# Transformer trunk: gated recurrence, sparse attention, dense and expert feed-forward layers

A Trainium2 kernel in raw Bass, and a series of changes to it. Each change is traced through the code, then its result is given.

The kernel runs a recurrent mixer, a dense feed-forward layer, a compressed-block attention and a top-2-of-8 expert layer over 256 tokens, with one hand-written instruction stream per engine and named semaphores as the only order between streams. In the expert layer the Pool queue scatters token rows to `x_rows` by `m_idx`, loads 128 rows per expert into `m_xg`, stores results to `y_rows` and gathers them back. The Tensor engine transposes `m_xg` into PSUM bank 7 in two halves with `turn_x`, and the Scalar and Vector engines split each half into `x_hi` and the remainder `x_lo`. Weight parts arrive through `raw`, are split into `w_hi` and `w_lo`, and feed three-term products whose down sums collect in banks 5 and 6. One pass covers ranks 0 to 127 of every expert, and a second pass runs only under `most > P`.

## The inputs

The reference program's inputs, by name, type and shape:

~~~text
x: float32 [1, 256, 1024]
norm_mix: float32 [2, 1024]
norm_ffn: float32 [2, 1024]
hgrn_w_in: float32 [1, 1024, 4096]
hgrn_w_out: float32 [1, 1024, 1024]
hgrn_g_norm: float32 [1, 128]
hgrn_lb_logits: float32 [1, 1024]
kv_norm: float32 [1024]
kv_w: float32 [1024, 1536]
cmp_pos_k: float32 [32, 64]
cmp_w1_k: float32 [2048, 256]
cmp_w2_k: float32 [256, 64]
cmp_pos_v: float32 [32, 64]
cmp_w1_v: float32 [2048, 256]
cmp_w2_v: float32 [256, 64]
k_norm: float32 [3, 64]
nsa_w_in: float32 [1, 1024, 1072]
nsa_w_out: float32 [1, 1024, 1024]
nsa_q_norm: float32 [1, 64]
ffn_w_gu: float32 [1, 1024, 5632]
ffn_w_down: float32 [1, 2816, 1024]
moe_router: float32 [1, 1024, 8]
moe_w_gu: float32 [1, 8, 1024, 7168]
moe_w_down: float32 [1, 8, 3584, 1024]
~~~

## The kernel

This version passes the check below. Parts that the changes do not touch are left out, as marked.

~~~python
from contextlib import ExitStack
import concourse.bass as bass
import numpy as np
from concourse import mybir
F32 = mybir.dt.float32
F32R = mybir.dt.float32r
BF16 = mybir.dt.bfloat16
U8 = mybir.dt.uint8
I32 = mybir.dt.int32
ALU = mybir.AluOpType
ACT = mybir.ActivationFunctionType
AX = mybir.AxisListType
P = 128
T, D = 256, 1024
TB, KD = T // P, D // P
NH_A, DH_A = 8, 128
NH, NG, GRP, DH = 16, 4, 4, 64
DA = DH + 2
FF, FFE, NE = 2816, 3584, 8
CB, CS, NCMP, CH = 32, 16, 15, 256
EPS, TINY, NEG = 1e-6, 1e-30, -1e30
SLOTS = 7
ARENA = 16384
ITEM = 4096
N_HGRN_IN, N_HGRN_OUT, N_GU, N_DOWN, N_KV, N_CMP, N_Q, N_OUT = 8, 2, 11, 6, 3, 2, 2, 2
I_HOUT = N_HGRN_IN
I_GU = I_HOUT + N_HGRN_OUT
I_DOWN = I_GU + N_GU
I_KV = I_DOWN + N_DOWN
I_CMP = I_KV + N_KV
I_Q = I_CMP + N_CMP
I_OUT = I_Q + N_Q
I_MOE = I_OUT + N_OUT
HALF, RAWS, PARTS = ITEM // 2, 7, 3
NCH = FFE // 512
PER_E = 3 * NCH
HALVES = 2 * PER_E
QUART, F_PARTS = ITEM // 4, 3
N_QUART = 4 * N_GU + FF // P
ROWS = 2 * P
C_ID, C_IOTA, C_TRI = 0, 128, 256
C_QPOS = 384
C_KPOS = C_QPOS + TB * NH * 2
C_CMASK = C_KPOS + TB * 2
C_CPOS = C_CMASK + TB * 32
C_TIE = C_CPOS + 2
C_HALF = C_TIE + 64
C_EBASE = C_HALF + 8
C_ONE = C_EBASE + TB * NE
C_ALL = C_ONE + 1
LEVELS = [0, 1, 2, 4, 8, 16, 32, 64, 128]
MLEV = 8
G_MIX0, G_MIX1, G_FFN0, G_FFN1, G_KV, G_HG = 0, 8, 16, 24, 32, 40
R_GAIN = 41
GQ, GK = 0, 1
def constants():
# ... lines 57 to 77 left out
    f[:, C_EBASE:C_EBASE + TB * NE] = np.tile(np.arange(NE), TB)
# ... lines 79 to 87 left out
class Steps:
    def __init__(self, eng, sem):
        self.eng, self.sem, self.n, self.loop = eng, sem, 0, None
    def __call__(self, ins):
        self.n += 1
        ins.then_inc(self.sem, 1)
        self.eng.wait_ge(self.sem, self.n if self.loop is None else self.loop + self.n)
def trunk(nc, x, norm_mix, norm_ffn, hgrn_w_in, hgrn_w_out, hgrn_g_norm, kv_norm, kv_w,
          cmp_pos_k, cmp_w1_k, cmp_w2_k, cmp_pos_v, cmp_w1_v, cmp_w2_v, k_norm,
          nsa_w_in, nsa_w_out, nsa_q_norm, ffn_w_gu, ffn_w_down, moe_router, moe_w_gu, moe_w_down,
          const_f32, const_masks, out):
    with ExitStack() as ctx:
        def sb(name, shape, dt=F32):
            return ctx.enter_context(nc.sbuf_tensor(name, shape, dt))
        def sem(name):
            return ctx.enter_context(nc.semaphore(name))
# ... lines 104 to 118 left out
        bank = ctx.enter_context(nc.psum_tensor("bank", [P, 8, 512], F32))
        class Area:
            def __init__(self, at=0):
                self.at = at
            def __call__(self, *dims):
                n = int(np.prod(dims))
                v = arena[:, self.at:self.at + n]
                self.at += n
                assert self.at <= ARENA, self.at
                if len(dims) == 1:
                    return v
                names = "abcd"[:len(dims)]
                kw = {names[i]: dims[i] for i in range(1, len(dims))}
                return v.rearrange(f"p ({' '.join(names)}) -> p {' '.join(names)}", **kw)
        def over(name, shape, at):
            return nc.alloc_sbuf_tensor_at(name, shape, F32R, offset=at)
# ... lines 135 to 145 left out
        A = Area()
# ... lines 147 to 155 left out
        A = Area(2 * N_GU * T)
        f_sl = A(4, 256)
        f_hm = A(2, TB, 256)
        A = Area()
# ... lines 160 to 168 left out
        U = A.at
# ... lines 170 to 180 left out
        A = Area(U)
# ... lines 182 to 186 left out
        A = Area()
        m_sel, m_cnt, m_lg = A(TB, NE), A(TB, NE), A(TB, NE)
        m_cmp, m_cmp2 = A(TB, NE, NE), A(TB, NE, NE)
        m_one, m_two, m_pick = A(2, TB, NE), A(2, TB, NE), A(2, TB)
        m_wt = A(2, TB)
        m_wr = A(KD, NE)
        m_sl = A(2, 512)
        m_h = A(2, 512)
        m_y = A(D)
        flag = sb("flag", [P, 1], I32)
        m_idx = sb("m_idx", [P, 2 * TB], I32)
        m_xg = xs[:, 0, :]
        m_got = ring[:, 3:5, 0:2 * D].rearrange("p b (j n) -> p b j n", j=2)
        b_zero = arena[:, U + 4096:U + 4096 + 512]
        x_rows = nc.dram_tensor("x_rows", [(NE + 1) * ROWS, D], F32, kind="Internal").ap()
        y_rows = nc.dram_tensor("y_rows", [NE * ROWS, D], F32, kind="Internal").ap()
# ... lines 203 to 230 left out
            sem(n) for n in ("s_ps", "max_ready", "p_ready", "pT_ps", "pT_ready", "av_ps", "av_taken"))
        bo_ps, bo_dve, bo_act = sem("bo_ps"), sem("bo_dve"), sem("bo_act")
        lg_ps, lg_shift, lg_exp, sel_ready, rank_ps, route_ready = (
            sem(n) for n in ("lg_ps", "lg_shift", "lg_exp", "sel_ready", "rank_ps", "route_ready"))
        raw_full = [sem(f"raw_full{n}") for n in range(RAWS)]
        hi_ready, lo_ready, w_free = sem("hi_ready"), sem("lo_ready"), sem("w_free")
        zero_made, x_zero, idx_ready, x_put, x_full, x_ps, x_hi_ok, x_lo_ok = (
            sem(n) for n in ("zero_made", "x_zero", "idx_ready", "x_put", "x_full", "x_ps", "x_hi_ok", "x_lo_ok"))
        e_sl, e_h, e_hT_ps, t_hi_ok, t_lo_ok, y_ready, y_out = (
            sem(n) for n in ("e_sl", "e_h", "e_hT_ps", "t_hi_ok", "t_lo_ok", "y_ready", "y_out"))
        y_got = [sem(f"y_got{tb}") for tb in range(TB)]
        out_done = sem("out_done")
        dve_step, act_step, pool_step, dve_loop = sem("dve_step"), sem("act_step"), sem("pool_step"), sem("dve_loop")
        init_ok, masks_ok = sem("init_ok"), sem("masks_ok")
        S_SS, S_MS, S_RS = 0, 8, 16
        S_O = 32
        S_K = 96
        S_Q = 160
        S_C = 272
        S_CM = 288
        S_A = 400
        S_L = 440
        block = ctx.enter_context(nc.Block())
        def slot(i):
            return ring[:, i % SLOTS, :]
        def halves(v, m):
            return v.rearrange("p n t -> p (n t)").rearrange("p (b w m) -> p b w m", w=2, m=m)
        def full(i):
            return 32 * (i // SLOTS + 1)
        def quarter_used(d):
            n, a = divmod(d, 4)
            if n < N_GU:
                return (gu_ps, 2 * n + 2) if a == 3 else (q_used, 3 * n + a + 1)
            return q_used, 3 * N_GU + d - 4 * N_GU + 1
        def quarter(d):
            s, a = (I_GU + d // 4) % SLOTS, slice(QUART * (d % 4), QUART * (d % 4) + QUART)
            return ring[:, s, a], ring_lo[s][:, a]
        def left(i):
            if i < I_HOUT:
                return proj_ready, 2 * i + 2
            if i < I_GU:
                return res_ps, 2 * (i - I_HOUT) + 2
            if i < I_DOWN:
                return gu_ps, 2 * (i - I_GU) + 2
            if i < I_KV - 1:
                return quarter_used(4 * (i - I_GU) + 3)
            if i < I_KV:
                return res_ps, 8
            if i < I_CMP:
                return kv_ps, 2 * (i - I_KV) + 2
            if i < I_Q:
                return hid_ps, 2
            if i < I_OUT:
                return q_ps, 2 * (i - I_Q) + 2
            return res_ps, 8 + 2 * (i - I_OUT) + 2
        def gu_item(c, half):
            return half if c == 0 else 3 * c - 1 + half
        def down_item(c):
            return 3 * c + 4 if c < NCH - 1 else PER_E - 1
        expert_items = sorted([(gu_item(c, g), "gate up".split()[g], c) for c in range(NCH) for g in range(2)]
                              + [(down_item(c), "down", c) for c in range(NCH)])
        def used(s, E):
            return w_free, E * HALVES + (s + 1 + PARTS)
        def part_of(s, w):
            return w[s % PARTS][:, :].rearrange("p (k c) -> p k c", c=D if expert_items[s // 2][1] == "down" else 512)
        def split_part(eng, s, E):
            if s >= HALVES:
                s, E = s - HALVES, E + 1
            eng.wait_ge(w_free, E * HALVES + (s + 1))
            eng.wait_ge(raw_full[s % RAWS], E * (16 * HALVES // RAWS) + 16 * (s // RAWS + 1))
            return s, E
        @block.sync
        def _(sp):
            sp.dma_start(h[:, 0, :], x[0, 0:P, :]).then_inc(x_in, 16)
            sp.dma_start(h[:, 1, :], x[0, P:T, :]).then_inc(x_in, 16)
            g = arena[:, 0:128]
            for k, (w, r) in enumerate(((norm_mix, G_MIX0), (norm_ffn, G_FFN0))):
                sp.dma_start(g[r:r + 16, :], w.rearrange("l (k p) -> (l k) p", p=P)).then_inc(gain_in, 16)
            sp.dma_start(g[G_KV:G_KV + 8, :], kv_norm.rearrange("(k p) -> k p", p=P)).then_inc(gain_in, 16)
            sp.dma_start(g[G_HG:G_HG + 1, :], hgrn_g_norm).then_inc(gain_in, 16)
            sp.dma_start(arena[GQ:GQ + 1, 128:128 + DH], nsa_q_norm).then_inc(gain_in, 16)
            sp.dma_start(arena[GK:GK + 3, 128:128 + DH], k_norm).then_inc(gain_in, 16)
            i = 0
            def load(parts):
                nonlocal i
                if i >= SLOTS:
                    sp.wait_ge(*left(i - SLOTS))
                for dst, src in parts:
                    sp.dma_start(dst, src).then_inc(slot_full[i % SLOTS], 16)
                i += 1
            def columns(w, c0):
                dst = slot(i).rearrange("p (k c) -> p k c", k=KD)
                src = w[:, c0:c0 + 512].rearrange("(k p) c -> p k c", p=P)
                return [(dst[:, 4 * a:4 * a + 4, :], src[:, 4 * a:4 * a + 4, :]) for a in range(2)]
# ... lines 325 to 351 left out
            def halves_of(e, E, first, last):
                for s in range(first, last):
                    (_, kind, c), a = expert_items[s // 2], s % 2
                    if not (isinstance(E, int) and HALVES * E + s < RAWS):
                        sp.wait_ge(lo_ready, E * HALVES + (s - RAWS + 1))
                    if kind == "down":
                        src = moe_w_down[0, bass.ds(e, 1), c * 512 + a * 256:c * 512 + (a + 1) * 256, :]
                    else:
                        c0 = (kind == "up") * FFE + c * 512
                        src = moe_w_gu[0, bass.ds(e, 1), 512 * a:512 * a + 512, c0:c0 + 512]
                    src = src.rearrange("o (k p) c -> p (o k) c", p=P)
                    dst = raw[:, s % RAWS, :].rearrange("p (k c) -> p k c", c=D if kind == "down" else 512)
                    sp.dma_start(dst, src).then_inc(raw_full[s % RAWS], 16)
            def all_experts(first, E0):
                halves_of(0, E0, first, RAWS)
                with sp.Fori(0, NE - 1) as e:
                    halves_of(e, e + E0, RAWS, HALVES)
                    halves_of(e + 1, e + (E0 + 1), 0, RAWS)
                halves_of(NE - 1, E0 + NE - 1, RAWS, HALVES)
                halves_of(0, E0 + NE, 0, PARTS - 1)
            sp.wait_ge(zero_made, 1)
            for a in range(2):
                sp.dma_start(x_rows.rearrange("(n p) c -> p n c", p=P)[:, 0:2 * NE + 1, 512 * a:512 * a + 512],
                             b_zero.unsqueeze(1).broadcast_to([P, 2 * NE + 1, 512])).then_inc(x_zero, 16)
                sp.dma_start(y_rows.rearrange("(n q p) c -> q p n c", q=2, p=P)[1, :, :, 512 * a:512 * a + 512],
                             b_zero.unsqueeze(1).broadcast_to([P, NE, 512])).then_inc(x_zero, 16)
            sp.wait_ge(*left(I_Q))
            all_experts(0, 0)
            sp.wait_ge(route_ready, 3)
            most = sp.value_load(flag[0:1, 0:1], min_val=0, max_val=T)
            with sp.If(most > P):
                all_experts(PARTS - 1, NE)
        @block.gpsimd
        def _(pool):
# ... lines 386 to 390 left out
            def inverse_rms(sums, n, width, got, count, told):
                pool.wait_ge(got, count)
                mean = small[:, sums + n:sums + 2 * n]
                step(pool.tensor_scalar(mean, small[:, sums:sums + n], 1.0 / width, EPS, ALU.mult, ALU.add))
                pool.tensor_tensor(small[:, sums + 2 * n:sums + 3 * n], mean,
                                   cf[:, C_HALF:C_HALF + n], ALU.pow).then_inc(told, 1)
            def norm(i):
                for tb in range(TB):
                    inverse_rms(S_SS + 3 * (2 * i + tb), 1, D, ss_ready, 2 * i + tb + 1, rs_ready)
# ... lines 400 to 410 left out
            norm(2)
            pool.memset(b_zero, 0.0).then_inc(zero_made, 1)
            pool.wait_ge(zero_made, 1)
            pool.dma_start(x_rows[(2 * NE + 1) * P:, :].rearrange("p (a c) -> p a c", a=2),
                           b_zero.unsqueeze(1).broadcast_to([P, 2, 512])).then_inc(y_out, 16)
            for j in range(4):
                inverse_rms(S_K + 12 * j, 4, DH, kv_ss, j + 1, kv_rs)
# ... lines 418 to 420 left out
            norm(3)
            def rows(block, e, q):
                return block[bass.ds(e * ROWS + q * P, P), :]
            def all_experts(E0, q):
                if q:
                    pool.wait_ge(x_ps, 2 * (E0 + 1))
                    pool.dma_start(m_xg, rows(x_rows, 0, q)).then_inc(x_full, 16)
                with pool.Fori(0, NE) as e:
                    E = e + E0
                    pool.wait_ge(x_ps, E * 2 + (2 * q + 2))
                    pool.dma_start(m_xg, rows(x_rows, e + 1, q)).then_inc(x_full, 16)
                    pool.wait_ge(y_ready, E + 2)
                    pool.dma_start(rows(y_rows, e, q), m_y).then_inc(y_out, 16)
                pool.wait_ge(y_out, 16 * (E0 + NE + 1))
            pool.wait_ge(x_zero, 64)
            pool.wait_ge(y_out, 16)
            pool.wait_ge(idx_ready, 1)
            pool.wait_ge(xs_ready, 8)
            for j in range(2):
                for tb in range(TB):
                    n = TB * j + tb
                    pool.indirect_dma_start(x_rows, bass.IndirectOffsetOnAxis(m_idx[:, n:n + 1], 0),
                                            xs[:, tb, :], None).then_inc(x_put, 16)
            pool.wait_ge(x_put, 64)
            pool.dma_start(m_xg, rows(x_rows, 0, 0)).then_inc(x_full, 16)
            pool.wait_ge(route_ready, 3)
            most = pool.value_load(flag[0:1, 0:1], min_val=0, max_val=T)
            all_experts(0, 0)
            with pool.If(most > P):
                all_experts(NE, 1)
            pool.wait_ge(lo_ready, NE * HALVES + PARTS - 1)
            for tb in range(TB):
                for j in range(2):
                    n = TB * j + tb
                    pool.indirect_dma_start(m_got[:, tb, j, :], None, y_rows,
                                            bass.IndirectOffsetOnAxis(m_idx[:, n:n + 1], 0)).then_inc(y_got[tb], 16)
        @block.scalar
        def _(act):
            step = Steps(act, act_step)
            def norm(i, h_count):
                for tb in range(TB):
                    if i == 0:
                        act.wait_ge(x_in, 32)
                    else:
                        act.wait_ge(h_ready, h_count[tb])
                    act.activation(xs[:, tb, :], h[:, tb, :], ACT.Square,
                                   accum_out=small[:, S_SS + 3 * (2 * i + tb):S_SS + 3 * (2 * i + tb) + 1]
                                   ).then_inc(ss_ready, 1)
            def transposed(i, g0):
                for b in (1, 3):
                    act.wait_ge(xT_ps, 4 * i + b + 1)
                    for k in (2 * b, 2 * b + 1):
                        last = act.activation(xT[:, k, :], bank[:, b, 256 * (k % 2):256 * (k % 2) + 256],
                                              ACT.Copy, scale=gain[:, g0 + k:g0 + k + 1])
                last.then_inc(xT_act, 1)
# ... lines 476 to 494 left out
            for n in range(9):
# ... lines 496 to 509 left out
                if n < 8:
                    act.wait_ge(proj_ready, 9 + n)
                    it, tb = divmod(n % 4, 2)
                    dst = (a_v if n < 4 else a_sg)[:, tb, 512 * it:512 * it + 512]
                    act.activation(dst, bank[:, n % 4, :], ACT.Copy).then_inc(qv_taken, 1)
            act.wait_ge(qv_taken, 12)
            act.activation(a_sg[:, :, :], a_sg[:, :, :], ACT.Silu).then_inc(sg_ready, 1)
# ... lines 517 to 527 left out
            def round_to(n):
                for d in range(quarters[0], min(n, N_QUART)):
                    act.wait_ge(slot_full[(I_GU + d // 4) % SLOTS], full(I_GU + d // 4))
                    if d >= F_PARTS:
                        act.wait_ge(*quarter_used(d - F_PARTS))
                    act.activation(f_whi[d % F_PARTS][:, :], quarter(d)[0], ACT.Copy).then_inc(q_hi, 1)
                quarters[0] = n
            round_to(F_PARTS)
            norm(1, (3, 4))
            act.wait_ge(xT_ps, 8)
            for k in range(KD):
                act.activation(f_xhi[:, k, :], bank[:, k // 2, 256 * (k % 2):256 * (k % 2) + 256],
                               ACT.Copy, scale=gain[:, G_FFN0 + k:G_FFN0 + k + 1]).then_inc(f_x_ok, 1)
            for n in range(N_GU + 1):
                round_to(min(4 * n + 6, 4 * N_GU + F_PARTS))
# ... lines 543 to 548 left out
                if n:
                    act.wait_ge(hT_ps, n)
                    act.activation(f_hhi[:, 2 * n - 2:2 * n, :].rearrange("p b t -> p (b t)"), bank[:, 4 + (n - 1) % 2, :],
                                   ACT.Copy).then_inc(f_h_ok, 1)
            round_to(N_QUART)
            norm(2, (6, 8))
# ... lines 555 to 560 left out
            for j in range(6):
                it, tb = divmod(j, 2)
                act.wait_ge(kv_ps, j + 1)
                if it == 0:
                    act.activation(b_raw[:, tb, 0:512].rearrange("p (g v d) -> p v g d", v=2, g=NG),
                                   bank[:, j % 4, :].rearrange("p (v g d) -> p v g d", v=2, g=NG),
                                   ACT.Copy).then_inc(kv_raw, 1)
                else:
                    if j > 2:
# ... lines 570 to 604 left out
            for b in (1, 3):
                act.wait_ge(bo_ps, b + 1)
                for k in (2 * b, 2 * b + 1):
                    last = act.activation(xT[:, k, :], bank[:, b, 256 * (k % 2):256 * (k % 2) + 256], ACT.Copy)
            last.then_inc(bo_act, 1)
            act.wait_ge(o_added, 16)
# ... lines 611 to 615 left out
            splits = [0]
            def split_to(n, E):
                for s0 in range(splits[0], n):
                    s, E1 = split_part(act, s0, E)
                    act.activation(w_hi[s % PARTS][:, :], raw[:, s % RAWS, :], ACT.Copy).then_inc(hi_ready, 1)
                splits[0] = n
            def gathered(half, G):
                act.wait_ge(x_ps, G * 2 + (half + 1))
                for k in range(4 * half, 4 * half + 4):
                    last = act.activation(x_hi[:, k, :], bank[:, 7, P * (k % 4):P * (k % 4) + P], ACT.Copy,
                                          scale=gain[:, G_FFN1 + k:G_FFN1 + k + 1])
                last.then_inc(x_hi_ok, 1)
            def hidden(c, E):
                act.wait_ge(e_hT_ps, E * NCH + (c + 1))
                act.activation(t_hi[:, c % 2, :, :], bank[:, 4, :], ACT.Copy).then_inc(t_hi_ok, 1)
            def expert(e, E, q):
                for c in range(NCH):
                    s = 2 * gu_item(c, 0) + 1
                    split_to(s + PARTS, E)
                    act.wait_ge(*used(s, E))
                    if c >= 2:
                        act.wait_ge(e_h, E * NCH + (c - 1))
                    act.activation(m_sl[:, c % 2, :], bank[:, 2 * (c % 2), :], ACT.Silu).then_inc(e_sl, 1)
                    if c:
                        hidden(c - 1, E)
                split_to(2 * gu_item(NCH - 1, 1) + 1 + PARTS, E)
                gathered(0, E + (1 + q))
                split_to(2 * down_item(NCH - 2) + PARTS, E)
                hidden(NCH - 1, E)
                gathered(1, E + (1 + q))
                split_to(HALVES - 1 + PARTS, E)
                act.wait_ge(*used(HALVES - 1, E))
                act.wait_ge(y_out, E * 16 + 16)
                act.activation(m_y[:, :], bank[:, 5:7, :].rearrange("p b n -> p (b n)"), ACT.Copy).then_inc(y_ready, 1)
                splits[0] = PARTS - 1
            def all_experts(E0, q):
                gathered(0, E0 + q)
                gathered(1, E0 + q)
                with act.Fori(0, NE) as e:
                    expert(e, e + E0, q)
            split_to(PARTS - 1, 0)
            all_experts(0, 0)
            act.wait_ge(route_ready, 3)
            most = act.value_load(flag[0:1, 0:1], min_val=0, max_val=T)
# ... lines 660 to 666 left out
        def _(dve):
            step = Steps(dve, dve_step)
            dve.wait_ge(const_in, 32)
            def norm(i):
                for tb in range(TB):
                    dve.wait_ge(rs_ready, 2 * i + tb + 1)
                    dve.tensor_scalar(xs[:, tb, :], h[:, tb, :],
                                      small[:, S_SS + 3 * (2 * i + tb) + 2:S_SS + 3 * (2 * i + tb) + 3],
                                      None, ALU.mult).then_inc(xs_ready, 1)
            def transposed(i, g0, dst=xT, banks=(0, 2), told=xT_dve):
                for b in banks:
                    dve.wait_ge(xT_ps, 4 * i + b + 1)
                    for k in (2 * b, 2 * b + 1):
                        last = dve.tensor_scalar(dst[:, k, :], bank[:, b, 256 * (k % 2):256 * (k % 2) + 256],
                                                 gain[:, g0 + k:g0 + k + 1], None, ALU.mult)
                last.then_inc(told, 1)
            norm(0)
# ... lines 684 to 756 left out
            def rest_to(n):
                for d in range(quarters[0], min(n, N_QUART)):
                    dve.wait_ge(q_hi, d + 1)
                    dve.tensor_tensor(quarter(d)[1], quarter(d)[0], f_whi[d % F_PARTS][:, :].bitcast(F32),
                                      ALU.subtract).then_inc(q_lo, 1)
                quarters[0] = n
            rest_to(F_PARTS)
            def residual(first, order, b0=0):
                for j, (tb, half) in enumerate(order):
                    dve.wait_ge(res_ps, first + j + 1)
                    dst = h[:, tb, 512 * half:512 * half + 512]
                    dve.tensor_tensor(dst, dst, bank[:, b0 + j, :], ALU.add).then_inc(h_ready, 1)
# ... lines 769 to 797 left out
            def normed(j, n, width, job_sem, ss, rs, st, src, dst, told, pos):
                dve.wait_ge(job_sem, j + 1)
                dve.tensor_reduce(small[:, st:st + n], b_sq[:, 0:n * width].rearrange("p (n d) -> p n d", n=n),
                                  AX.X, ALU.add).then_inc(ss, 1)
                dve.wait_ge(rs, j + 1)
                dve.tensor_tensor(dst[:, :, 0:DH], src.rearrange("p (n d) -> p n d", n=n),
                                  small[:, st + 2 * n:st + 3 * n].unsqueeze(2).broadcast_to([P, n, DH]), ALU.mult)
                dve.tensor_copy(dst[:, :, DH:DA], pos).then_inc(told, 1)
# ... lines 806 to 813 left out
            for j in range(4):
                br, tb = divmod(j, 2)
                dve.wait_ge(kT_ps, j + 1)
                dve.tensor_scalar(b_kT[0:DA, br, :, P * tb:P * tb + P],
                                  bank[0:DA, 4 + j, :].rearrange("p (g t) -> p g t", g=NG),
                                  gnar[0:DA, GK + 1 + br:GK + 2 + br], None, ALU.mult).then_inc(kT_ready, 1)
            for tb in range(TB):
                dve.wait_ge(cT_ps, tb + 1)
# ... lines 822 to 847 left out
            dve.wait_ge(kcT_ps, 1)
            dve.tensor_scalar(b_kc[0:DA, :], bank[0:DA, 5, 0:P], gnar[0:DA, GK:GK + 1], None,
                              ALU.mult).then_inc(kcT_ready, 1)
            for tb in range(TB):
                dve.wait_ge(gate_exp, tb + 1)
                step(dve.tensor_scalar(b_gate[:, tb, :], b_gate[:, tb, :], 1.0, None, ALU.add))
                step(dve.reciprocal(b_gate[:, tb, :], b_gate[:, tb, :]))
            for j in range(5):
# ... lines 856 to 864 left out
                if j:
                    it, tb = divmod(j - 1, 2)
                    for a in range(2):
                        dve.wait_ge(qT_ps, 2 * (j - 1) + a + 1)
                        hh = 8 * it + 4 * a
                        dve.tensor_scalar(b_qT[0:DA, hh:hh + 4, P * tb:P * tb + P],
                                          bank[0:DA, 4 + (2 * (j - 1) + a) % 4, :].rearrange("p (n t) -> p n t", n=4),
                                          gnar[0:DA, GQ:GQ + 1], None, ALU.mult).then_inc(qT_ready, 1)
            for tb in range(TB):
                st = S_CM + 48 * tb
                cp = b_cp
                if tb == 0:
                    dve.wait_ge(x_zero, 64)
                    dve.wait_ge(y_out, 16)
                dve.wait_ge(cs_ps, tb + 1)
                if tb:
                    dve.wait_ge(cpT_ps, tb)
                step(dve.tensor_tensor(cp, bank[:, tb, :].rearrange("p (n c) -> p n c", n=NH),
                                       cf[:, C_CMASK + 32 * tb:C_CMASK + 32 * tb + 32].unsqueeze(1)
                                       .broadcast_to([P, NH, 32]), ALU.add))
                step(dve.tensor_reduce(small[:, st:st + 16], cp, AX.X, ALU.max))
                step(dve.tensor_scalar(small[:, st:st + 16], small[:, st:st + 16], NEG / 10, None, ALU.max))
                dve.tensor_tensor(cp, cp, small[:, st:st + 16].unsqueeze(2).broadcast_to([P, NH, 32]),
                                  ALU.subtract).then_inc(cs_shift, 1)
                dve.wait_ge(cs_exp, tb + 1)
                step(dve.tensor_reduce(small[:, st + 16:st + 32], cp, AX.X, ALU.add))
                step(dve.tensor_scalar(small[:, st + 16:st + 32], small[:, st + 16:st + 32], TINY, None, ALU.max))
                step(dve.reciprocal(small[:, st + 16:st + 32], small[:, st + 16:st + 32]))
                gt = b_gate[:, tb, :].rearrange("p (g j b) -> p j g b", g=NG, b=3)[:, :, :, 0]
                sj = small[:, st + 16:st + 32].rearrange("p (j g) -> p j g", j=GRP)
                step(dve.tensor_tensor(sj, sj, gt, ALU.mult))
                dve.tensor_tensor(cp, cp, small[:, st + 16:st + 32].unsqueeze(2).broadcast_to([P, NH, 32]),
                                  ALU.mult).then_inc(cp_ready, 1)
                dve.wait_ge(cpT_ps, tb + 1)
# ... lines 899 to 933 left out
            def maxima(u):
                st = S_A + 16 * (u % 2)
                src = (bank[:, 0, :].rearrange("p (j k) -> p j k", j=4) if u % 2 == 0
                       else bank[:, 1:3, :].rearrange("p b (j k) -> p (b j) k", j=2))
                dve.wait_ge(s_ps, u + 1)
                step(dve.tensor_reduce(small[:, st:st + 4], src, AX.X, ALU.max))
                dve.tensor_scalar(small[:, st:st + 4], small[:, st:st + 4], -1.0, None, ALU.mult).then_inc(max_ready, 1)
            maxima(0)
            for u in range(17):
# ... lines 943 to 947 left out
                    probs(u)
            for b in (0, 2):
                dve.wait_ge(bo_ps, b + 1)
                for k in (2 * b, 2 * b + 1):
                    last = dve.tensor_copy(xT[:, k, :], bank[:, b, 256 * (k % 2):256 * (k % 2) + 256])
            last.then_inc(bo_dve, 1)
            residual(8, [(tb, c) for c in range(2) for tb in range(TB)], 4)
            norm(3)
            transposed(3, G_FFN1)
            wide4 = [P, TB, NE, NE]
            dve.wait_ge(lg_ps, 2)
            step(dve.tensor_copy(m_lg, bank[:, 4, 0:TB * NE].rearrange("p (b e) -> p b e", b=TB)))
            mine, other = m_lg.unsqueeze(3).broadcast_to(wide4), m_lg.unsqueeze(2).broadcast_to(wide4)
            tie = cf[:, C_TIE:C_TIE + 64].rearrange("p (e j) -> p e j", e=NE).unsqueeze(1).broadcast_to(wide4)
            step(dve.tensor_tensor(m_cmp, other, mine, ALU.is_equal))
            step(dve.tensor_tensor(m_cmp, m_cmp, tie, ALU.mult))
            step(dve.tensor_tensor(m_cmp2, other, mine, ALU.is_gt))
            step(dve.tensor_tensor(m_cmp, m_cmp, m_cmp2, ALU.add))
            step(dve.tensor_reduce(m_cnt, m_cmp, AX.X, ALU.add))
            dve.tensor_scalar(m_sel, m_cnt, 2.0, None, ALU.is_lt).then_inc(sel_ready, 1)
            for j in range(2):
                step(dve.tensor_scalar(m_one[:, j, :, :], m_cnt, float(j), None, ALU.is_equal))
            two = [P, 2, TB, NE]
            step(dve.tensor_tensor(m_two, m_one, m_lg.unsqueeze(1).broadcast_to(two), ALU.mult))
            step(dve.tensor_reduce(m_wt, m_two, AX.X, ALU.add))
            dve.tensor_tensor(m_wt[:, 1, :], m_wt[:, 1, :], m_wt[:, 0, :], ALU.subtract).then_inc(lg_shift, 1)
            dve.wait_ge(rank_ps, 1)
            step(dve.tensor_tensor(m_two, m_one, bank[:, 5, 0:TB * NE].rearrange("p (b e) -> p b e", b=TB)
                                   .unsqueeze(1).broadcast_to(two), ALU.mult))
            step(dve.tensor_reduce(m_pick, m_two, AX.X, ALU.add))
            dve.tensor_copy(m_idx[:, :], m_pick.rearrange("p j b -> p (j b)")).then_inc(idx_ready, 1)
            dve.tensor_reduce(small[:, S_L + 4:S_L + 5], bank[:, 5, 16:24], AX.X, ALU.max).then_inc(route_ready, 2)
            dve.wait_ge(route_ready, 2)
            dve.tensor_copy(flag[:, :], small[:, S_L + 4:S_L + 5]).then_inc(route_ready, 1)
            dve.wait_ge(lg_exp, 1)
            step(dve.tensor_scalar(m_wt[:, 0, :], m_wt[:, 1, :], 1.0, None, ALU.add))
            step(dve.reciprocal(m_wt[:, 0, :], m_wt[:, 0, :]))
            step(dve.tensor_tensor(m_wt[:, 1, :], m_wt[:, 1, :], m_wt[:, 0, :], ALU.mult))
            dve.memset(small[:, 505:506], 0.0).then_inc(y_ready, 1)
            dve.memset(small[:, 504:505], 0.0).then_inc(w_free, PARTS)
            splits = [0]
            def split_to(n, E):
                for s0 in range(splits[0], n):
                    s, E1 = split_part(dve, s0, E)
                    dve.wait_ge(hi_ready, E1 * HALVES + (s + 1))
                    dve.tensor_tensor(w_lo[s % PARTS][:, :], raw[:, s % RAWS, :], w_hi[s % PARTS][:, :].bitcast(F32),
                                      ALU.subtract).then_inc(lo_ready, 1)
                splits[0] = n
            def gathered(half, G):
                dve.wait_ge(x_hi_ok, G * 2 + (half + 1))
                for k in range(4 * half, 4 * half + 4):
                    last = dve.scalar_tensor_tensor(x_lo[:, k, :], bank[:, 7, P * (k % 4):P * (k % 4) + P],
                                                    gain[:, G_FFN1 + k:G_FFN1 + k + 1], x_hi[:, k, :].bitcast(F32),
                                                    ALU.mult, ALU.subtract)
                last.then_inc(x_lo_ok, 1)
            def hidden(c, E):
                dve.wait_ge(t_hi_ok, E * NCH + (c + 1))
                dve.tensor_tensor(t_lo[:, c % 2, :, :].rearrange("p b t -> p (b t)"), bank[:, 4, :],
                                  t_hi[:, c % 2, :, :].bitcast(F32).rearrange("p b t -> p (b t)"),
                                  ALU.subtract).then_inc(t_lo_ok, 1)
            def expert(e, E, q):
                for c in range(NCH):
                    if c:
                        split_to(2 * gu_item(c, 0) + 1 + PARTS, E)
                        hidden(c - 1, E)
                    s = 2 * gu_item(c, 1) + 1
                    split_to(s + PARTS, E)
                    dve.wait_ge(e_sl, E * NCH + (c + 1))
                    dve.wait_ge(*used(s, E))
                    dve.tensor_tensor(m_h[:, c % 2, :], m_sl[:, c % 2, :], bank[:, 2 * (c % 2) + 1, :],
                                      ALU.mult).then_inc(e_h, 1)
                gathered(0, E + (1 + q))
                split_to(2 * down_item(NCH - 2) + PARTS, E)
                hidden(NCH - 1, E)
                gathered(1, E + (1 + q))
                split_to(HALVES - 1 + PARTS, E)
                splits[0] = PARTS - 1
            def all_experts(E0, q):
                gathered(0, E0 + q)
                gathered(1, E0 + q)
                with dve.Fori(0, NE) as e:
                    expert(e, e + E0, q)
            split_to(PARTS - 1, 0)
            all_experts(0, 0)
            dve.wait_ge(route_ready, 3)
            most = dve.value_load(flag[0:1, 0:1], min_val=0, max_val=T)
# ... lines 1034 to 1044 left out
        def _(pe):
            mm, tp = nc.tensor.matmul, nc.tensor.transpose
            pe.wait_ge(const_in, 32)
            def transposed(src, told, b0=0):
                for tb in range(TB):
                    for k in range(KD):
                        last = tp(bank[:, b0 + k // 2, 256 * (k % 2) + P * tb:256 * (k % 2) + P * tb + P],
                                  src[:, tb, P * k:P * k + P], ident)
                        if tb and k % 2:
                            last.then_inc(told, 1)
            def norm(i):
                for tb in range(TB):
                    pe.wait_ge(xs_ready, 2 * i + tb + 1)
                    for k in range(KD):
                        last = tp(bank[:, k // 2, 256 * (k % 2) + P * tb:256 * (k % 2) + P * tb + P],
                                  xs[:, tb, P * k:P * k + P], ident)
                        if tb and k % 2:
                            last.then_inc(xT_ps, 1)
            def arrived(i):
                pe.wait_ge(slot_full[i % SLOTS], full(i))
            def cols(i):
                return slot(i).rearrange("p (k c) -> p k c", k=KD)
# ... lines 1067 to 1133 left out
            def out_product(i0, lhs, b0=0):
                for c in range(2):
                    arrived(i0 + c)
                    for tb in range(TB):
                        for k in range(KD):
                            last = mm(bank[:, b0 + 2 * c + tb, :], lhs[:, k, P * tb:P * tb + P], cols(i0 + c)[:, k, :],
                                      start=k == 0, stop=k == KD - 1)
                        last.then_inc(res_ps, 1)
# ... lines 1142 to 1145 left out
            def parts(d, width):
                pe.wait_ge(q_lo, d + 1)
                return [v.rearrange("p (k c) -> p k c", c=width) for v in (f_whi[d % F_PARTS][:, :], quarter(d)[1])]
            def split_product(dst, hi, lo, w, k, start, stop):
                for n, (x_, w_) in enumerate(((hi, w[0]), (hi, w[1]), (lo, w[0]))):
                    done = [mm(out_, x_, w_[:, k, 512 * b:512 * b + 512], start=start and n == 0, stop=stop and n == 2)
                            for b, out_ in enumerate(dst)]
                return done
# ... lines 1154 to 1304 left out
            def turn(u):
                tb = u % 2
                pe.wait_ge(p_ready, u + 1)
                if u >= 2:
                    pe.wait_ge(pT_ready, u - 1)
                for j in range(GRP):
                    for kb in range(tb + 1):
                        n = (tb + 1) * j + kb
                        b = 3 if tb == 0 else 4 + n // 4
                        last = tp(bank[:, b, P * (n % 4):P * (n % 4) + P], b_p[:, tb, j, P * kb:P * kb + P], ident)
                last.then_inc(pT_ps, 1)
# ... lines 1316 to 1344 left out
            for tb in range(TB):
# ... lines 1346 to 1348 left out
                last.then_inc(lg_ps, 1)
            pe.wait_ge(sel_ready, 1)
            tri, ones = cf[:, C_TRI:C_TRI + P], cf[:, C_ONE:C_ONE + 1].broadcast_to([P, P])
            base = cf[:, C_EBASE:C_EBASE + NE]
# ... lines 1353 to 1358 left out
            mm(bank[:, 5, 8:16], tri, m_sel[:, 1, :], start=False, stop=True)
            mm(bank[:, 5, 16:24], ones, m_sel[:, 0, :], start=True, stop=False)
            mm(bank[:, 5, 16:24], ones, m_sel[:, 1, :], start=False, stop=True).then_inc(rank_ps, 1)
            def turn_x(half, G):
                pe.wait_ge(x_full, G * 16 + 16)
                for k in range(4 * half, 4 * half + 4):
                    last = tp(bank[:, 7, P * (k % 4):P * (k % 4) + P], m_xg[:, P * k:P * k + P], ident)
                last.then_inc(x_ps, 1)
            def product(dst, s, E, hi, lo, width, start, stop):
                pe.wait_ge(lo_ready, E * HALVES + (s + 1))
                wh, wl = part_of(s, w_hi), part_of(s, w_lo)
                for k in range(HALF // width):
                    for n, (x_, w) in enumerate(((hi, wh), (hi, wl), (lo, wh))):
                        for b, out_ in enumerate(dst):
                            last = mm(out_, x_[k], w[:, k, 512 * b:512 * b + 512],
                                      start=start and k == 0 and n == 0,
                                      stop=stop and k == HALF // width - 1 and n == 2)
                last.then_inc(w_free, 1)
            def wide(c, up, E):
                for a in range(2):
                    ks = range(4 * a, 4 * a + 4)
                    product([bank[:, 2 * (c % 2) + up, :]], 2 * gu_item(c, up) + a, E,
                            [x_hi[:, k, :] for k in ks], [x_lo[:, k, :] for k in ks], 512, a == 0, a == 1)
            def turn(c, E):
                pe.wait_ge(e_h, E * NCH + (c + 1))
                for b in range(4):
                    last = tp(bank[:, 4, P * b:P * b + P], m_h[:, c % 2, P * b:P * b + P], ident)
                last.then_inc(e_hT_ps, 1)
            def down(c, E, halves=(0, 1)):
                pe.wait_ge(t_lo_ok, E * NCH + (c + 1))
                for a in halves:
                    bs = range(2 * a, 2 * a + 2)
                    product([bank[:, 5, :], bank[:, 6, :]], 2 * down_item(c) + a, E,
                            [t_hi[:, c % 2, b, :] for b in bs], [t_lo[:, c % 2, b, :] for b in bs], D,
                            c == 0 and a == 0, c == NCH - 1 and a == 1)
            def expert(e, E, q):
                pe.wait_ge(x_lo_ok, E * 2 + (2 * q + 2))
                for c in range(NCH):
                    if c >= 2:
                        pe.wait_ge(e_h, E * NCH + (c - 1))
                    wide(c, 0, E)
                    if c:
                        if c > 1:
                            pe.wait_ge(t_lo_ok, E * NCH + (c - 1))
                        turn(c - 1, E)
                    wide(c, 1, E)
                    if c:
                        if c == 1:
                            pe.wait_ge(y_ready, E + 1)
                        if c < NCH - 1:
                            down(c - 1, E)
                turn_x(0, E + (1 + q))
                down(NCH - 2, E, (0,))
                turn(NCH - 1, E)
                pe.wait_ge(x_lo_ok, E * 2 + (2 * q + 3))
                turn_x(1, E + (1 + q))
                down(NCH - 2, E, (1,))
                down(NCH - 1, E)
            def all_experts(E0, q):
                if q:
                    pe.wait_ge(x_lo_ok, 2 * (E0 + 1))
                turn_x(0, E0 + q)
                pe.wait_ge(x_lo_ok, 2 * (E0 + q) + 1)
                turn_x(1, E0 + q)
                with pe.Fori(0, NE) as e:
                    expert(e, e + E0, q)
            all_experts(0, 0)
            pe.wait_ge(route_ready, 3)
# ... lines 1427 to 1429 left out
_INS = ["x", "norm_mix", "norm_ffn", "hgrn_w_in", "hgrn_w_out", "hgrn_g_norm", "kv_norm", "kv_w",
# ... lines 1431 to 1433 left out
def kernel(**inputs):
# ... lines 1435 to 1442 left out
    for name, a in arrays.items():
        args.append(nc.dram_tensor(name, a.shape, mybir.dt.from_np(a.dtype), kind="ExternalInput").ap())
    args.append(nc.dram_tensor("out_h", (1, T, D), F32, kind="ExternalOutput").ap())
# ... lines 1446 to 1449 left out
~~~

## The check

Each version is built for the chip and then run in the instruction-level simulator with its race detector on. The run must end, and the outputs must be finite and agree with the reference within bounds. A version can fail by a data race (a PSUM bank conflict among them), a semaphore race, a deadlock, NaN or inf, wrong values, a read of memory that it has not written, or a refusal by the build. The simulator fills memory that was never written with NaN and refuses most reads of bytes that still belong to an earlier tile.

## Change 1, to the kernel above

~~~diff
--- before.py
+++ after.py
@@ -993,10 +993,10 @@
                     dve.tensor_tensor(w_lo[s % PARTS][:, :], raw[:, s % RAWS, :], w_hi[s % PARTS][:, :].bitcast(F32),
                                       ALU.subtract).then_inc(lo_ready, 1)
                 splits[0] = n
-            def gathered(half, G):
+            def gathered(half, G, b=7):
                 dve.wait_ge(x_hi_ok, G * 2 + (half + 1))
                 for k in range(4 * half, 4 * half + 4):
-                    last = dve.scalar_tensor_tensor(x_lo[:, k, :], bank[:, 7, P * (k % 4):P * (k % 4) + P],
+                    last = dve.scalar_tensor_tensor(x_lo[:, k, :], bank[:, b, P * (k % 4):P * (k % 4) + P],
                                                     gain[:, G_FFN1 + k:G_FFN1 + k + 1], x_hi[:, k, :].bitcast(F32),
                                                     ALU.mult, ALU.subtract)
                 last.then_inc(x_lo_ok, 1)
@@ -1024,7 +1024,7 @@
                 splits[0] = PARTS - 1
             def all_experts(E0, q):
                 gathered(0, E0 + q)
-                gathered(1, E0 + q)
+                gathered(1, E0 + q, 6)
                 with dve.Fori(0, NE) as e:
                     expert(e, e + E0, q)
             split_to(PARTS - 1, 0)
~~~

The change gives the Vector engine's `gathered` a bank argument, 7 by default, and passes 6 for the second half in its `all_experts` preamble. Two things are to be checked: whether `gathered(1, E0 + q, 6)` subtracts `x_hi` from the same bank that `turn_x(1, E0 + q)` fills, and whether that read of bank 6 is ordered against every other engine's access to bank 6.

`turn_x(1, 0)` transposes chunks 4 to 7 of `m_xg` into `bank[:, 7, P * (k % 4):P * (k % 4) + P]`. The Scalar engine's `gathered(1, E0 + q)` reads that bank and writes `x_hi` for k = 4 to 7. The Vector engine, past `x_hi_ok` >= 2, now forms `x_lo` as bank 6 times `gain` minus `x_hi`. Bank 6 was the source of the third add in `residual(8, ..., 4)` (b0 + j = 4 + 2), and `turn_x` puts no row of `m_xg` there.

Bank 6 itself is ordered. The Tensor engine's next printed write to it is `down(0, 0)`, which follows `pe.wait_ge(x_lo_ok, E * 2 + (2 * q + 2))`, a count of 2 that this very read completes. So there is no race, only wrong data.

`product` adds (hi, wh), (hi, wl) and (lo, wh). With this remainder, hi + lo equals bank 6 times gain, so columns 512 to 1023 of expert 0's rows are replaced in the `wh` terms of every gate and up product. Later experts use the default 7. Tokens routed to expert 0 come out wrong.

Verdict: it gives wrong values.

Result: the version gave wrong values.

~~~text
output 0 (1, 256, 1024): relative error 2.662e-01 (under 2e-2 is asked for); farthest at (0, 10, 507): 14.734374046325684 for -3.7067065238952637
~~~

## Change 2, to the kernel above

~~~diff
--- before.py
+++ after.py
@@ -190,6 +190,7 @@
         m_one, m_two, m_pick = A(2, TB, NE), A(2, TB, NE), A(2, TB)
         m_wt = A(2, TB)
         m_wr = A(KD, NE)
+        m_P = A(TB, P)
         m_sl = A(2, 512)
         m_h = A(2, 512)
         m_y = A(D)
@@ -234,8 +235,8 @@
             sem(n) for n in ("lg_ps", "lg_shift", "lg_exp", "sel_ready", "rank_ps", "route_ready"))
         raw_full = [sem(f"raw_full{n}") for n in range(RAWS)]
         hi_ready, lo_ready, w_free = sem("hi_ready"), sem("lo_ready"), sem("w_free")
-        zero_made, x_zero, idx_ready, x_put, x_full, x_ps, x_hi_ok, x_lo_ok = (
-            sem(n) for n in ("zero_made", "x_zero", "idx_ready", "x_put", "x_full", "x_ps", "x_hi_ok", "x_lo_ok"))
+        zero_made, x_zero, idx_ready, P_ready, x_put, x_full, x_ps, x_hi_ok, x_lo_ok = (
+            sem(n) for n in ("zero_made", "x_zero", "idx_ready", "P_ready", "x_put", "x_full", "x_ps", "x_hi_ok", "x_lo_ok"))
         e_sl, e_h, e_hT_ps, t_hi_ok, t_lo_ok, y_ready, y_out = (
             sem(n) for n in ("e_sl", "e_h", "e_hT_ps", "t_hi_ok", "t_lo_ok", "y_ready", "y_out"))
         y_got = [sem(f"y_got{tb}") for tb in range(TB)]
@@ -442,7 +443,6 @@
                     pool.indirect_dma_start(x_rows, bass.IndirectOffsetOnAxis(m_idx[:, n:n + 1], 0),
                                             xs[:, tb, :], None).then_inc(x_put, 16)
             pool.wait_ge(x_put, 64)
-            pool.dma_start(m_xg, rows(x_rows, 0, 0)).then_inc(x_full, 16)
             pool.wait_ge(route_ready, 3)
             most = pool.value_load(flag[0:1, 0:1], min_val=0, max_val=T)
             all_experts(0, 0)
@@ -619,10 +619,10 @@
                     s, E1 = split_part(act, s0, E)
                     act.activation(w_hi[s % PARTS][:, :], raw[:, s % RAWS, :], ACT.Copy).then_inc(hi_ready, 1)
                 splits[0] = n
-            def gathered(half, G):
+            def gathered(half, G, b=7):
                 act.wait_ge(x_ps, G * 2 + (half + 1))
                 for k in range(4 * half, 4 * half + 4):
-                    last = act.activation(x_hi[:, k, :], bank[:, 7, P * (k % 4):P * (k % 4) + P], ACT.Copy,
+                    last = act.activation(x_hi[:, k, :], bank[:, b, P * (k % 4):P * (k % 4) + P], ACT.Copy,
                                           scale=gain[:, G_FFN1 + k:G_FFN1 + k + 1])
                 last.then_inc(x_hi_ok, 1)
             def hidden(c, E):
@@ -650,7 +650,7 @@
                 splits[0] = PARTS - 1
             def all_experts(E0, q):
                 gathered(0, E0 + q)
-                gathered(1, E0 + q)
+                gathered(1, E0 + q, 6)
                 with act.Fori(0, NE) as e:
                     expert(e, e + E0, q)
             split_to(PARTS - 1, 0)
@@ -951,6 +951,7 @@
                 for k in (2 * b, 2 * b + 1):
                     last = dve.tensor_copy(xT[:, k, :], bank[:, b, 256 * (k % 2):256 * (k % 2) + 256])
             last.then_inc(bo_dve, 1)
+            dve.memset(m_sel, 0.0)
             residual(8, [(tb, c) for c in range(2) for tb in range(TB)], 4)
             norm(3)
             transposed(3, G_FFN1)
@@ -964,7 +965,7 @@
             step(dve.tensor_tensor(m_cmp2, other, mine, ALU.is_gt))
             step(dve.tensor_tensor(m_cmp, m_cmp, m_cmp2, ALU.add))
             step(dve.tensor_reduce(m_cnt, m_cmp, AX.X, ALU.add))
-            dve.tensor_scalar(m_sel, m_cnt, 2.0, None, ALU.is_lt).then_inc(sel_ready, 1)
+            dve.tensor_scalar(m_sel[:, 0:TB, :], m_cnt, 2.0, None, ALU.is_lt).then_inc(sel_ready, 1)
             for j in range(2):
                 step(dve.tensor_scalar(m_one[:, j, :, :], m_cnt, float(j), None, ALU.is_equal))
             two = [P, 2, TB, NE]
@@ -1017,7 +1018,7 @@
                     dve.tensor_tensor(m_h[:, c % 2, :], m_sl[:, c % 2, :], bank[:, 2 * (c % 2) + 1, :],
                                       ALU.mult).then_inc(e_h, 1)
                 gathered(0, E + (1 + q))
-                split_to(2 * down_item(NCH - 2) + PARTS, E)
+                split_to(2 * down_item(NCH - 2) + 1 + PARTS, E)
                 hidden(NCH - 1, E)
                 gathered(1, E + (1 + q))
                 split_to(HALVES - 1 + PARTS, E)
@@ -1384,9 +1385,9 @@
                 for b in range(4):
                     last = tp(bank[:, 4, P * b:P * b + P], m_h[:, c % 2, P * b:P * b + P], ident)
                 last.then_inc(e_hT_ps, 1)
-            def down(c, E, halves=(0, 1)):
+            def down(c, E):
                 pe.wait_ge(t_lo_ok, E * NCH + (c + 1))
-                for a in halves:
+                for a in range(2):
                     bs = range(2 * a, 2 * a + 2)
                     product([bank[:, 5, :], bank[:, 6, :]], 2 * down_item(c) + a, E,
                             [t_hi[:, c % 2, b, :] for b in bs], [t_lo[:, c % 2, b, :] for b in bs], D,
@@ -1405,14 +1406,13 @@
                     if c:
                         if c == 1:
                             pe.wait_ge(y_ready, E + 1)
-                        if c < NCH - 1:
-                            down(c - 1, E)
-                turn_x(0, E + (1 + q))
-                down(NCH - 2, E, (0,))
+                        if c == NCH - 1:
+                            turn_x(0, E + (1 + q))
+                        down(c - 1, E)
+                pe.wait_ge(t_lo_ok, E * NCH + (NCH - 1))
                 turn(NCH - 1, E)
                 pe.wait_ge(x_lo_ok, E * 2 + (2 * q + 3))
                 turn_x(1, E + (1 + q))
-                down(NCH - 2, E, (1,))
                 down(NCH - 1, E)
             def all_experts(E0, q):
                 if q:
~~~

The change adds `m_P` and `P_ready`, drops the first `m_xg` load, points a Scalar engine `gathered` at bank 6, clears `m_sel` early, and runs `down(NCH - 2)` whole. Two things are to be checked: whether `x_full` reaches the count `turn_x(0, 0)` awaits, and whether the Scalar engine's `gathered(1, E0 + q, 6)` reads the bank that `turn_x(1, E0 + q)` writes.

`turn_x(0, 0)` begins with `pe.wait_ge(x_full, G * 16 + 16)`, a count of 16. With the load after `pool.wait_ge(x_put, 64)` gone, Pool enters `all_experts(0, 0)`. There q is 0, so the load under `if q:` is skipped, and the loop's first act at E = 0 is `pool.wait_ge(x_ps, E * 2 + (2 * q + 2))`, a count of 2. `x_ps` rises only once `turn_x` has transposed. Pool needs two halves turned before it loads, and the Tensor engine needs one load before it turns any: `x_full` and `x_ps` both stay 0.

The Scalar engine parks in `gathered(0, 0)` on `x_ps` >= 1, and the Vector engine behind it on `x_hi_ok` >= 1.

The bank argument is a second fault. `turn_x(1, E0 + q)` writes bank 7, while `gathered(1, E0 + q, 6)` would take `x_hi` from bank 6. The remainder would then be large, and `product` has no lo times `wl` term to absorb it. That call stands behind `gathered(0, E0 + q)` in the Scalar stream and is never reached: the kernel deadlocks first.

Verdict: it deadlocks.

Result: the version deadlocked.

~~~text
DeadlockException: Deadlock detected!
simulate(): machine quiescent with 29 timeline(s) still parked — deadlock:
  core 0 I-1901: parked on SemWait { wait: SyncWait { sync_type: semaphore, id: 229, ant_name: Some("x_ps"), wait_mode: sem_ge_imm, wait_value: Some(1), wait_reg: None }, receive_overhead_ns: 8 }
  core 0 I-1902: parked on DeviceAcquire { device: Engine { engine: Activation, component: WAIT_STAGE }, role: OTHER, parts: DeviceParts { mask: 65535, mode: 0 } }
  core 0 I-1903: parked on DeviceAcquire { device: Engine { engine: Activation, component: WAIT_STAGE }, role: OTHER, parts: DeviceParts { mask: 65535, mode: 0 } }
  core 0 I-1904: parked on DeviceAcquire { device: Engine { engine: Activation, component: WAIT_STAGE }, role: OTHER, parts: DeviceParts { mask: 65535, mode: 0 } }
[cut]
~~~

## Change 3, to the kernel above

This one passes the check and is taken as given; later changes start from it.

~~~diff
--- before.py
+++ after.py
@@ -373,8 +373,6 @@
             for a in range(2):
                 sp.dma_start(x_rows.rearrange("(n p) c -> p n c", p=P)[:, 0:2 * NE + 1, 512 * a:512 * a + 512],
                              b_zero.unsqueeze(1).broadcast_to([P, 2 * NE + 1, 512])).then_inc(x_zero, 16)
-                sp.dma_start(y_rows.rearrange("(n q p) c -> q p n c", q=2, p=P)[1, :, :, 512 * a:512 * a + 512],
-                             b_zero.unsqueeze(1).broadcast_to([P, NE, 512])).then_inc(x_zero, 16)
             sp.wait_ge(*left(I_Q))
             all_experts(0, 0)
             sp.wait_ge(route_ready, 3)
@@ -432,7 +430,7 @@
                     pool.wait_ge(y_ready, E + 2)
                     pool.dma_start(rows(y_rows, e, q), m_y).then_inc(y_out, 16)
                 pool.wait_ge(y_out, 16 * (E0 + NE + 1))
-            pool.wait_ge(x_zero, 64)
+            pool.wait_ge(x_zero, 16)
             pool.wait_ge(y_out, 16)
             pool.wait_ge(idx_ready, 1)
             pool.wait_ge(xs_ready, 8)
@@ -640,7 +638,7 @@
                         hidden(c - 1, E)
                 split_to(2 * gu_item(NCH - 1, 1) + 1 + PARTS, E)
                 gathered(0, E + (1 + q))
-                split_to(2 * down_item(NCH - 2) + PARTS, E)
+                split_to(2 * down_item(NCH - 2) + 1 + PARTS, E)
                 hidden(NCH - 1, E)
                 gathered(1, E + (1 + q))
                 split_to(HALVES - 1 + PARTS, E)
@@ -874,7 +872,7 @@
                 st = S_CM + 48 * tb
                 cp = b_cp
                 if tb == 0:
-                    dve.wait_ge(x_zero, 64)
+                    dve.wait_ge(x_zero, 32)
                     dve.wait_ge(y_out, 16)
                 dve.wait_ge(cs_ps, tb + 1)
                 if tb:
@@ -1017,7 +1015,7 @@
                     dve.tensor_tensor(m_h[:, c % 2, :], m_sl[:, c % 2, :], bank[:, 2 * (c % 2) + 1, :],
                                       ALU.mult).then_inc(e_h, 1)
                 gathered(0, E + (1 + q))
-                split_to(2 * down_item(NCH - 2) + PARTS, E)
+                split_to(2 * down_item(NCH - 2) + 1 + PARTS, E)
                 hidden(NCH - 1, E)
                 gathered(1, E + (1 + q))
                 split_to(HALVES - 1 + PARTS, E)
@@ -1384,9 +1382,9 @@
                 for b in range(4):
                     last = tp(bank[:, 4, P * b:P * b + P], m_h[:, c % 2, P * b:P * b + P], ident)
                 last.then_inc(e_hT_ps, 1)
-            def down(c, E, halves=(0, 1)):
+            def down(c, E):
                 pe.wait_ge(t_lo_ok, E * NCH + (c + 1))
-                for a in halves:
+                for a in range(2):
                     bs = range(2 * a, 2 * a + 2)
                     product([bank[:, 5, :], bank[:, 6, :]], 2 * down_item(c) + a, E,
                             [t_hi[:, c % 2, b, :] for b in bs], [t_lo[:, c % 2, b, :] for b in bs], D,
@@ -1405,18 +1403,15 @@
                     if c:
                         if c == 1:
                             pe.wait_ge(y_ready, E + 1)
-                        if c < NCH - 1:
-                            down(c - 1, E)
-                turn_x(0, E + (1 + q))
-                down(NCH - 2, E, (0,))
+                        if c == NCH - 1:
+                            turn_x(0, E + (1 + q))
+                        down(c - 1, E)
+                pe.wait_ge(t_lo_ok, E * NCH + (NCH - 1))
                 turn(NCH - 1, E)
                 pe.wait_ge(x_lo_ok, E * 2 + (2 * q + 3))
                 turn_x(1, E + (1 + q))
-                down(NCH - 2, E, (1,))
                 down(NCH - 1, E)
             def all_experts(E0, q):
-                if q:
-                    pe.wait_ge(x_lo_ok, 2 * (E0 + 1))
                 turn_x(0, E0 + q)
                 pe.wait_ge(x_lo_ok, 2 * (E0 + q) + 1)
                 turn_x(1, E0 + q)
~~~

## Change 4, on top of change 3

~~~diff
--- before.py
+++ after.py
@@ -373,6 +373,8 @@
             for a in range(2):
                 sp.dma_start(x_rows.rearrange("(n p) c -> p n c", p=P)[:, 0:2 * NE + 1, 512 * a:512 * a + 512],
                              b_zero.unsqueeze(1).broadcast_to([P, 2 * NE + 1, 512])).then_inc(x_zero, 16)
+                sp.dma_start(y_rows.rearrange("(n q p) c -> q p n c", q=2, p=P)[1, :, :, 512 * a:512 * a + 512],
+                             b_zero.unsqueeze(1).broadcast_to([P, NE, 512])).then_inc(x_zero, 16)
             sp.wait_ge(*left(I_Q))
             all_experts(0, 0)
             sp.wait_ge(route_ready, 3)
@@ -430,7 +432,7 @@
                     pool.wait_ge(y_ready, E + 2)
                     pool.dma_start(rows(y_rows, e, q), m_y).then_inc(y_out, 16)
                 pool.wait_ge(y_out, 16 * (E0 + NE + 1))
-            pool.wait_ge(x_zero, 16)
+            pool.wait_ge(x_zero, 64)
             pool.wait_ge(y_out, 16)
             pool.wait_ge(idx_ready, 1)
             pool.wait_ge(xs_ready, 8)
@@ -440,7 +442,6 @@
                     pool.indirect_dma_start(x_rows, bass.IndirectOffsetOnAxis(m_idx[:, n:n + 1], 0),
                                             xs[:, tb, :], None).then_inc(x_put, 16)
             pool.wait_ge(x_put, 64)
-            pool.dma_start(m_xg, rows(x_rows, 0, 0)).then_inc(x_full, 16)
             pool.wait_ge(route_ready, 3)
             most = pool.value_load(flag[0:1, 0:1], min_val=0, max_val=T)
             all_experts(0, 0)
@@ -617,10 +618,10 @@
                     s, E1 = split_part(act, s0, E)
                     act.activation(w_hi[s % PARTS][:, :], raw[:, s % RAWS, :], ACT.Copy).then_inc(hi_ready, 1)
                 splits[0] = n
-            def gathered(half, G):
+            def gathered(half, G, b=7):
                 act.wait_ge(x_ps, G * 2 + (half + 1))
                 for k in range(4 * half, 4 * half + 4):
-                    last = act.activation(x_hi[:, k, :], bank[:, 7, P * (k % 4):P * (k % 4) + P], ACT.Copy,
+                    last = act.activation(x_hi[:, k, :], bank[:, b, P * (k % 4):P * (k % 4) + P], ACT.Copy,
                                           scale=gain[:, G_FFN1 + k:G_FFN1 + k + 1])
                 last.then_inc(x_hi_ok, 1)
             def hidden(c, E):
@@ -872,7 +873,7 @@
                 st = S_CM + 48 * tb
                 cp = b_cp
                 if tb == 0:
-                    dve.wait_ge(x_zero, 32)
+                    dve.wait_ge(x_zero, 64)
                     dve.wait_ge(y_out, 16)
                 dve.wait_ge(cs_ps, tb + 1)
                 if tb:
@@ -1412,6 +1413,8 @@
                 turn_x(1, E + (1 + q))
                 down(NCH - 1, E)
             def all_experts(E0, q):
+                if q:
+                    pe.wait_ge(x_lo_ok, 2 * (E0 + 1))
                 turn_x(0, E0 + q)
                 pe.wait_ge(x_lo_ok, 2 * (E0 + q) + 1)
                 turn_x(1, E0 + q)
~~~

The change restores the `y_rows` zero fill, the `x_zero` waits of 64 and the `x_lo_ok` wait, removes the `m_xg` load before `all_experts(0, 0)`, and gives the Scalar engine's `gathered` a bank argument. Two things are to be checked: whether `x_full` and `x_ps` can each reach the first count awaited on them, and whether `m_xg` holds expert 0's rows when `turn_x(0, 0)` reads it.

After `pool.wait_ge(x_put, 64)` the Pool stream now goes to `route_ready` and into `all_experts(0, 0)`. With q = 0 the load under `if q:` is passed over. At E = 0 the loop first executes `pool.wait_ge(x_ps, E * 2 + (2 * q + 2))`, which asks for 2, and only then loads `m_xg` and adds 16 to `x_full`. The Tensor engine starts with `turn_x(0, 0)`, which asks for `x_full` >= 16 before its transposes and adds 1 to `x_ps` after them. Each side waits for the other from 0, so neither count moves.

The rest of the expert layer hangs on that pair. The Scalar engine's `gathered(0, 0)` waits for `x_ps` >= 1, and the Vector engine's waits for `x_hi_ok` >= 1.

`m_xg` is `xs[:, 0, :]`, the first token block that the scatters read, so it does not hold `rows(x_rows, 0, 0)`; the loop's own first load would bring `rows(x_rows, e + 1, q)`, expert 1. The wait keeps that data from being used. The default `b=7` keeps the Scalar read on the bank `turn_x` writes. All engines stop.

Verdict: it deadlocks.

Result: the version deadlocked.

~~~text
DeadlockException: Deadlock detected!
simulate(): machine quiescent with 29 timeline(s) still parked — deadlock:
  core 0 I-1901: parked on SemWait { wait: SyncWait { sync_type: semaphore, id: 228, ant_name: Some("x_ps"), wait_mode: sem_ge_imm, wait_value: Some(1), wait_reg: None }, receive_overhead_ns: 8 }
  core 0 I-1902: parked on DeviceAcquire { device: Engine { engine: Activation, component: WAIT_STAGE }, role: OTHER, parts: DeviceParts { mask: 65535, mode: 0 } }
  core 0 I-1903: parked on DeviceAcquire { device: Engine { engine: Activation, component: WAIT_STAGE }, role: OTHER, parts: DeviceParts { mask: 65535, mode: 0 } }
  core 0 I-1904: parked on DeviceAcquire { device: Engine { engine: Activation, component: WAIT_STAGE }, role: OTHER, parts: DeviceParts { mask: 65535, mode: 0 } }
[cut]
~~~

## Change 5, on top of change 3

~~~diff
--- before.py
+++ after.py
@@ -373,6 +373,8 @@
             for a in range(2):
                 sp.dma_start(x_rows.rearrange("(n p) c -> p n c", p=P)[:, 0:2 * NE + 1, 512 * a:512 * a + 512],
                              b_zero.unsqueeze(1).broadcast_to([P, 2 * NE + 1, 512])).then_inc(x_zero, 16)
+                sp.dma_start(y_rows.rearrange("(n q p) c -> q p n c", q=2, p=P)[1, :, :, 512 * a:512 * a + 512],
+                             b_zero.unsqueeze(1).broadcast_to([P, NE, 512])).then_inc(x_zero, 16)
             sp.wait_ge(*left(I_Q))
             all_experts(0, 0)
             sp.wait_ge(route_ready, 3)
@@ -430,7 +432,7 @@
                     pool.wait_ge(y_ready, E + 2)
                     pool.dma_start(rows(y_rows, e, q), m_y).then_inc(y_out, 16)
                 pool.wait_ge(y_out, 16 * (E0 + NE + 1))
-            pool.wait_ge(x_zero, 16)
+            pool.wait_ge(x_zero, 64)
             pool.wait_ge(y_out, 16)
             pool.wait_ge(idx_ready, 1)
             pool.wait_ge(xs_ready, 8)
@@ -872,7 +874,7 @@
                 st = S_CM + 48 * tb
                 cp = b_cp
                 if tb == 0:
-                    dve.wait_ge(x_zero, 32)
+                    dve.wait_ge(x_zero, 64)
                     dve.wait_ge(y_out, 16)
                 dve.wait_ge(cs_ps, tb + 1)
                 if tb:
@@ -1412,6 +1414,8 @@
                 turn_x(1, E + (1 + q))
                 down(NCH - 1, E)
             def all_experts(E0, q):
+                if q:
+                    pe.wait_ge(x_lo_ok, 2 * (E0 + 1))
                 turn_x(0, E0 + q)
                 pe.wait_ge(x_lo_ok, 2 * (E0 + q) + 1)
                 turn_x(1, E0 + q)
~~~

The change restores the zero fill of `y_rows`, the two `x_zero` waits of 64, and the Tensor engine's `x_lo_ok` wait before the second pass. Two things are to be checked: whether the DMAs that increment `x_zero` add up to 64 ahead of both waits, and whether `x_lo_ok` reaches `2 * (E0 + 1)` without needing anything the Tensor engine issues after that wait.

The Sync engine's loop over `a` issues two DMAs per trip, one to `x_rows` and one to `y_rows`, each adding 16 to `x_zero`: 4 × 16 = 64. The version it starts from already reaches 32 from the two `x_rows` fills, and no wait stands between the four, so 64 is reachable wherever 32 was. By the Trainium skill's page on DMA, only the full increment means that the data has landed. At 64 all four fills have, so Pool's scatters and its later `rows(y_rows, e, q)` stores come after them, and the Vector engine's wait ends after the last of these fills has read `b_zero`.

The restored wait asks for 2 * (8 + 1) = 18 on `x_lo_ok`. The Vector engine adds 2 in its preamble and 2 in each of 8 experts: 18. The last comes from `gathered(1, 8)`, which needs `x_hi_ok` 18, hence `x_ps` 18 from `turn_x(1, 8)`. Ahead of it stand parts up to 41, needing product 38 done, and `hidden(6, 7)`, needing `turn(6, 7)`. Expert 7 issues all three before the wait. Bank 7 is then read out before `turn_x(0, 9)` overwrites it.

Verdict: it passes the check.

Result: the version passed the check.
